# Two-layer block: bidirectional state-space scan, differential and grouped-query attention

A Trainium2 kernel in Tile, and a series of changes to it. Each change is traced through the code, then its result is given.

The Python code first records every operation in a `Plan`, where `record` derives `op.preds` from overlapping boxes of each buffer and from finished matmul groups in a PSUM tile. `schedule` then chooses an order under the slot counts in `SIZES`, and `emit` writes the operations in that order, making each tile when it is first used. In each of two layers, `ssm_steps` scans 128-token chunks in both directions while `weave` interleaves `diff_steps`, and `gqa_steps` computes grouped-query attention. Projections split fp32 operands into high and low `F32R` parts and sum three products in PSUM. Branch results go through `y_d` in DRAM to a sigmoid-gated sum, followed by residual and normalization stages.

## The inputs

The reference program's inputs, by name, type and shape:

~~~text
x: float32 [1, 256, 1024]
c: float32 [1, 1024]
ctx: float32 [1, 256, 1024]
c_ctx: float32 [1024]
ada_w: float32 [2, 1024, 6144]
ada_b: float32 [2, 6144]
w_in: float32 [2, 1024, 12864]
b_gate: float32 [2, 3072]
ssm_conv_w: float32 [2, 5, 3072]
ssm_conv_b: float32 [2, 3072]
ssm_dt_bias: float32 [2, 2, 32]
ssm_a_log: float32 [2, 2, 32]
ssm_d: float32 [2, 32]
ssm_norm_w: float32 [2, 2048]
w_ssm_out: float32 [2, 2048, 1024]
gqa_q_norm: float32 [2, 128]
gqa_k_norm: float32 [2, 128]
w_gqa_out: float32 [2, 1024, 1024]
diff_lambda: float32 [2, 4, 64]
diff_norm_w: float32 [2, 128]
w_diff_out: float32 [2, 1024, 1024]
w_o: float32 [2, 1024, 1024]
ln1_g: float32 [2, 1024]
ln1_b: float32 [2, 1024]
ffn_w_in: float32 [2, 1024, 5632]
ffn_w_out: float32 [2, 2816, 1024]
ln2_g: float32 [2, 1024]
ln2_b: float32 [2, 1024]
~~~

## The kernel

This version passes the check below. Parts that the changes do not touch are left out, as marked.

~~~python
import heapq
import math
import numpy as np
import concourse.bass as bass
import concourse.tile as tile
from concourse import mybir
F32 = mybir.dt.float32
F32R = mybir.dt.float32r
AF = mybir.ActivationFunctionType
ALU = mybir.AluOpType
AX = mybir.AxisListType
PSUM = bass.MemoryType.PSUM
DRAM = bass.MemoryType.DRAM
D = 1024
NT = 512
NL = 256
DEPTH = 2
KT = D // 128
GRID_W = 64
ROPE_THETA = 10000.0
EPS = 1e-6
HID = 2816
ALPHA = (2 * DEPTH) ** 0.25
O_Z, O_XS, O_B, O_C, O_DT = 0, 2048, 4096, 4608, 5120
O_GQ, O_GK, O_GV = 5184, 6208, 6464
O_DQ, O_DK, O_DV, O_GATE = 6720, 7744, 8768, 9792
C_ADAB, C_BG, C_CB, C_NW, C_G1, C_B1 = 0, 48, 72, 96, 112, 120
C_CW, C_G2, C_B2, C_DW, C_QN, C_KN, C_D = 128, 248, 256, 264, 265, 266, 267
NPAR = 283
NCONST = 6 * 128 + 4 * 256 + 2
SIZES = {"cst": 1, "w4": 10, "s2": 64, "s1": 18, "sh": 8, "misc": 4, "tiny": 40, "ps": 8}
SLOT = {"cst": NCONST, "w4": 1024, "s2": 512, "s1": 256, "sh": 128, "misc": 288, "tiny": 32, "ps": 512}
def host_constants():
    def tables(head_dim):
        d_axis = head_dim // 2
        inv = ROPE_THETA ** (-np.arange(0, d_axis, 2, dtype=np.float32) / np.float32(d_axis))
        inv = inv.astype(np.float32)
        t = np.arange(NL)
        r = (t // GRID_W).astype(np.float32)[:, None] * inv
        c = (t % GRID_W).astype(np.float32)[:, None] * inv
        ang = np.concatenate([r, r, c, c], axis=-1)
        reps = 128 // head_dim
        return (np.tile(np.cos(ang).T, (reps, 1)).astype(np.float32),
                np.tile(np.sin(ang).T, (reps, 1)).astype(np.float32))
    def rotation(head_dim):
        q = head_dim // 4
        m = np.zeros((128, 128), np.float32)
        for b in range(0, 128, 2 * q):
            for i in range(q):
                m[b + q + i, b + i] = -1.0
                m[b + i, b + q + i] = 1.0
        return m
# ... lines 53 to 62 left out
class View:
    __slots__ = ("buf", "ops", "shape", "box", "dims")
    def __init__(self, buf, ops, shape, box, dims):
        self.buf, self.ops, self.shape, self.box, self.dims = buf, ops, tuple(shape), box, dims
    def _with(self, op, shape, dims=None):
        return View(self.buf, self.ops + (op,), shape, self.box, dims)
# ... lines 69 to 87 left out
    def rearrange(self, pattern, **sizes):
        lhs, rhs = pattern.split("->")
        def parse(t):
            out, group = [], None
            for w in t.replace("(", " ( ").replace(")", " ) ").split():
                if w == "(":
                    group = []
                elif w == ")":
                    out.append(group)
                    group = None
                elif group is not None:
                    group.append(w)
                else:
                    out.append([w])
            return out
        size = dict(sizes)
        for names, d in zip(parse(lhs), self.shape):
            known = math.prod(size[n] for n in names if n in size)
            for n in names:
                if n not in size:
                    size[n] = d // known
        return self._with(("rearrange", pattern, sizes), [math.prod(size[n] for n in g) for g in parse(rhs)])
    def unsqueeze(self, d):
        s = list(self.shape)
        s.insert(d, 1)
        return self._with(("unsqueeze", d), s)
    def to_broadcast(self, shape):
        return self._with(("to_broadcast", shape), shape)
    def bitcast(self, dt):
        return self._with(("bitcast", dt), self.shape, self.dims)
    def real(self):
        ap = self.buf.ap
        for op in self.ops:
            if op[0] == "idx":
                ap = ap[op[1]]
            elif op[0] == "rearrange":
                ap = ap.rearrange(op[1], **op[2])
            else:
                ap = getattr(ap, op[0])(op[1])
        return ap
# ... lines 128 to 130 left out
    def __init__(self, cls, shape, dt, tag, cap):
        self.cls, self.shape, self.dt, self.tag, self.cap = cls, shape, dt, tag, cap
        self.first = self.last = None
        self.left, self.held, self.ap = 0, False, None
        self.writes, self.reads, self.groups = [], [], []
def _overlap(a, b):
    return all(x0 < y1 and y0 < x1 for (x0, x1), (y0, y1) in zip(a, b))
def _covers(a, b):
    return all(x0 <= y0 and y1 <= x1 for (x0, x1), (y0, y1) in zip(a, b))
class Op:
    __slots__ = ("eng", "fn", "args", "kw", "dur", "preds", "succs", "bufs", "need", "ready", "start", "end", "nbytes",
                 "prio", "chain")
class Plan:
    def __init__(self, sizes):
        self.sizes = sizes
        self.ops, self.bufs = [], []
        self.shift = 0
        self.vector, self.scalar = _Eng(self, "DVE", "vector"), _Eng(self, "Act", "scalar")
        self.tensor, self.gpsimd = _Eng(self, "PE", "tensor"), _Eng(self, "Pool", "gpsimd")
        self.sync = _Eng(self, "SP", "sync")
    def tile(self, cls, shape, dt, tag=None, cap=None):
        b = Buf(cls, list(shape), dt, tag, cap)
        b.seq = len(self.bufs)
        self.bufs.append(b)
        return View(b, (), shape, tuple((0, s) for s in shape), list(range(len(shape))))
    @staticmethod
    def free(v):
        return math.prod(v.shape[1:])
    def cost(self, eng, fn, out, ins, kw):
        n = self.free(out) if isinstance(out, View) else 0
        src = ins[0] if ins else None
        sp = lambda v: isinstance(v, View) and v.buf.cls == "ps"
        if eng == "PE":
            if fn == "transpose":
                return 20 + src.shape[0] * 0.68
            rhs, m = ins[1], ins[0].shape[-1]
            n = self.free(rhs)
            if rhs.buf.dt == F32R:
                return n / 2.4 + 2 if n >= 256 else 4 * n / 2.4
            c = 4 * n / 2.4 + 4
            return c * 0.28 if m <= 32 else c * 0.6 if m <= 64 else max(c, 20)
        if eng == "DVE":
            if fn == "reciprocal":
                return 60 + 6.4 * n
            if fn == "tensor_reduce":
                return 70 + 1.04 * self.free(src)
            if fn in ("tensor_scalar", "tensor_copy", "memset"):
                slow = sp(out) or sp(src)
                return 65 + (1.04 if slow else 0.52) * n
            return 70 + 1.04 * n
        if eng == "Act":
            ptr = sum(isinstance(kw.get(k), View) for k in ("bias", "scale"))
            if fn == "mul":
                ptr = sum(isinstance(v, View) for v in ins[1:])
            return 0.833 * n + (51 if sp(src) else 92) + 93 * ptr
        return 70 + 2.1 * n
    def record(self, eng, fn, args, kw):
        op = Op()
        op.eng, op.fn, op.args, op.kw = eng, fn, args, kw
        outs, ins = [], []
        rest = list(args)
        if "out" in kw:
            outs.append(kw["out"])
        else:
            outs.append(rest.pop(0))
        if "accum_out" in kw:
            outs.append(kw["accum_out"])
        ins = rest + [v for k, v in kw.items() if k not in ("out", "accum_out")]
        k = len(self.ops)
        op.nbytes = 0
        if fn == "dma_start":
            v = kw["out"] if isinstance(kw["out"], View) else kw["in_"]
            op.nbytes = 4 * math.prod(v.shape)
            op.dur = 60
        else:
            op.dur = self.cost(eng, fn, outs[0], [v for v in ins if isinstance(v, View)], kw)
        preds, bufs = set(), []
        for v in ins:
            if isinstance(v, View):
                b = v.buf
                preds.update(j for x, j in b.writes if _overlap(x, v.box))
                b.reads.append((v.box, k))
                bufs.append(b)
        for v in outs:
            if isinstance(v, View):
                b = v.buf
                preds.update(j for x, j in b.writes if _overlap(x, v.box))
                preds.update(j for x, j in b.reads if _overlap(x, v.box))
                b.writes = [w for w in b.writes if not _covers(v.box, w[0])] + [(v.box, k)]
                b.reads = [w for w in b.reads if not _covers(v.box, w[0])]
                bufs.append(b)
        if eng == "PE" and kw.get("start", True):
            v = outs[0]
            a, z = v.box[0]
            preds.update(j for x, y, j in v.buf.groups if x < z and a < y)
            v.buf.groups = [w for w in v.buf.groups if not (a <= w[0] and w[1] <= z)]
        if eng == "PE" and kw.get("stop", True):
            outs[0].buf.groups.append((*outs[0].box[0], k))
        preds.discard(k)
        op.preds = preds
        op.bufs = list(dict.fromkeys(bufs))
        for b in op.bufs:
            if b.first is None:
                b.first = k
            b.last = k
            b.left += 1
        op.prio = k + self.shift
        self.ops.append(op)
    def schedule(self):
# ... lines 240 to 275 left out
        def allowed(b):
            if used[b.cls] >= self.sizes[b.cls]:
                return False
            if b.cap:
                key = (b.cls, b.tag)
                if count.get(key, 0) >= b.cap or fifo[key][-1] is not b:
                    return False
            if b.first > cur:
                seg = load[b.cls][cur:b.first]
                if seg.size and seg.max() + 1 > self.sizes[b.cls]:
                    return False
            return True
        def take(b):
            b.held = True
            used[b.cls] += 1
            load[b.cls][0:b.first] += 1
            if b.cap:
                key = (b.cls, b.tag)
                count[key] = count.get(key, 0) + 1
                fifo[key].pop()
        def drop(b):
            used[b.cls] -= 1
            load[b.cls][0:b.last + 1] -= 1
            if b.cap:
                count[(b.cls, b.tag)] -= 1
        left = n
        while left:
            while wait and wait[0][0] <= t:
                k = heapq.heappop(wait)[1]
                heapq.heappush(ready[ops[k].eng], (ops[k].prio, k))
# ... lines 306 to 375 left out
    def emit(self, nc, order, make_tile):
        def real(v):
            if isinstance(v, View):
                if v.buf.ap is None:
                    v.buf.ap = make_tile(v.buf)
                return v.real()
            return v
        attr = {"PE": nc.tensor, "DVE": nc.vector, "Act": nc.scalar, "Pool": nc.gpsimd, "SP": nc.sync}
        for k in order:
            op = self.ops[k]
            getattr(attr[op.eng], op.fn)(*[real(v) for v in op.args], **{a: real(v) for a, v in op.kw.items()})
class _Eng:
    def __init__(self, plan, eng, name):
        self._plan, self._eng = plan, eng
    def __getattr__(self, fn):
        return lambda *args, **kw: self._plan.record(self._eng, fn, args, kw)
def trunk(tc, x, c, cx, c_ctx, ada_w, ada_b, w_in, b_gate, conv_w, conv_b, dt_bias, a_log, ssm_d, norm_w,
# ... lines 393 to 395 left out
    V, A, T, G, S = plan.vector, plan.scalar, plan.tensor, plan.gpsimd, plan.sync
    def t2(n=512, dt=F32, tag=None, cap=None):
        return plan.tile("s2", [128, n], dt, tag, cap)
    def t1(n=256, dt=F32, tag=None, cap=None):
        return plan.tile("s1", [128, n], dt, tag, cap)
    def th(n=128, tag=None, cap=None):
        return plan.tile("sh", [128, n], F32, tag, cap)
    def tiny(n, p=128):
        return plan.tile("tiny", [p, n], F32)
    def psum(tag=None, cap=None):
        return plan.tile("ps", [128, 512], F32, tag, cap)
    def psd():
        return psum("d", 4)
    def dram(shape):
        return plan.tile("dram", shape, F32)
    cst = plan.tile("cst", [128, NCONST], F32)
# ... lines 412 to 417 left out
    def transpose(o, i):
        T.transpose(o, i, ident[:i.shape[0], :i.shape[0]])
    def load_raw(src, kt, cols):
        raw = plan.tile("w4", [128, kt, cols], F32, "raw", 4)
        S.dma_start(out=raw, in_=src.rearrange("(k p) c -> p k c", p=128))
        return raw
    def load_w(src, kt, cols):
        raw = load_raw(src, kt, cols)
        wh = plan.tile("w4", [128, kt, cols], F32R, "wh", 4)
        wl = plan.tile("w4", [128, kt, cols], F32R, "wl", 4)
        A.copy(wh, raw)
        V.tensor_sub(wl, raw, wh.bitcast(F32))
        return wh, wl
    def dense(ps, w, kn, xs, first=True, last=True, c0=0, cols=128):
        wh, wl = w
        s = slice(c0, c0 + cols)
        for k in range(kn):
            xh, xl = xs(k)
            T.matmul(ps, wh[:, k, s], xh, start=first and k == 0, stop=False)
            T.matmul(ps, wh[:, k, s], xl, start=False, stop=False)
            T.matmul(ps, wl[:, k, s], xh, start=False, stop=last and k == kn - 1)
    def split(h, l, src):
        A.copy(h, src)
        V.tensor_sub(l, src, h.bitcast(F32))
    def sigmoid(o, src, bias=0.0):
        A.activation(o, src, AF.Exp, scale=-1.0, bias=bias)
        A.activation(o, o, AF.Ln, bias=1.0)
        A.activation(o, o, AF.Exp, scale=-1.0)
    def rsqrt(o, src, n):
        A.activation(o, src, AF.Ln, bias=eps, scale=1.0 / n)
        A.activation(o, o, AF.Exp, scale=-0.5)
    def mm3(ps, ah, al, bh, bl, start, stop):
        T.matmul(ps, ah, bh, start=start, stop=False)
        T.matmul(ps, ah, bl, start=False, stop=False)
        T.matmul(ps, al, bh, start=False, stop=stop)
# ... lines 453 to 468 left out
    def load_params(i):
# ... lines 470 to 489 left out
        p = plan.tile("misc", [128, NPAR], F32)
# ... lines 491 to 515 left out
    def make_ada(i, cc):
        if i not in ada:
            ada[i] = plan.tile("misc", [128, 48, 2], F32)
# ... lines 519 to 534 left out
    def mod_cols(i, m, gb):
        t = plan.tile("tiny", [128, 2, 2, KT], F32)
# ... lines 537 to 548 left out
    def alpha_cols(i, g0, b0):
        t = plan.tile("tiny", [128, 2, KT], F32)
        V.tensor_scalar(t[:, 0, :], par[i][:, g0:g0 + 8], ALPHA, None, ALU.mult)
        V.tensor_scalar(t[:, 1, :], par[i][:, b0:b0 + 8], ALPHA, None, ALU.mult)
        return t
# ... lines 554 to 580 left out
    for i in range(DEPTH):
        need_ctx = i < DEPTH - 1
        T0 = 0 if need_ctx else NL
        TN = NT - T0
        P, W = par[i], w_in[i]
# ... lines 586 to 589 left out
        def xcols(a, b):
            return lambda k: (xT[k][0][:, a:b], xT[k][1][:, a:b])
        def proj(col, a, cols=128, halves=False):
            w = load_w(W[:, col:col + cols], KT, cols)
            ps = psd()
            if halves and a == 0:
                dense(ps[0:cols, 0:256], w, KT, xcols(0, 256), cols=cols)
                dense(ps[0:cols, 256:512], w, KT, xcols(256, 512), cols=cols)
            else:
                dense(ps[0:cols, 0:NT - a], w, KT, xcols(a, NT), cols=cols)
            return ps
# ... lines 601 to 603 left out
        tok = lambda: plan.tile("s1", [128, 4, 64], F32)
        adt_tok, dt_tok, f_tok, nf_tok, wdec, etot = [tok() for _ in range(6)]
        def do_dt():
# ... lines 607 to 617 left out
            for k in (15, 13, 11, 9, 7, 5, 3):
                V.scalar_tensor_tensor(pl, pl, 1.0 / k, e, ALU.add, ALU.mult)
            V.scalar_tensor_tensor(pl, pl, 1.0, z, ALU.add, ALU.mult)
            V.scalar_tensor_tensor(xx, pl, 2.0, xx, ALU.mult, ALU.add)
            V.tensor_scalar(pl, xx, nega[i][:, 0:1], -1.0, ALU.mult, ALU.mult)
            ps2 = psum()
            for cc in range(4):
                transpose(ps2[:, cc * 64:cc * 64 + 64], pl[:, cc * 128:(cc + 1) * 128])
                transpose(ps2[:, 256 + cc * 64:320 + cc * 64], xx[:, cc * 128:(cc + 1) * 128])
            V.tensor_copy(fl(adt_tok), ps2[:, 0:256])
            A.copy(fl(dt_tok), ps2[:, 256:512])
            ps3 = psum()
            for cc in range(4):
                s = slice(cc * 128, (cc + 1) * 128)
                T.matmul(ps3[0:32, s], adt_tok[:, cc, 0:32], up, start=True, stop=True)
                T.matmul(ps3[32:64, s], adt_tok[:, cc, 32:64], lo, start=True, stop=True, tile_position=(0, 32))
            fT = t2()[0:64]
            V.tensor_copy(fT, ps3[0:64])
            G.dma_start(out=f_d, in_=fT)
            ps4 = psum()
            for cc in range(4):
                transpose(ps4[:, cc * 64:cc * 64 + 64], fT[:, cc * 128:(cc + 1) * 128])
            T.matmul(ps4[:, 256:512], ones, fl(adt_tok), start=True, stop=True)
            V.tensor_copy(fl(f_tok), ps4[:, 0:256])
            V.tensor_scalar(nf_tok, f_tok, -1.0, None, ALU.mult)
            A.activation(fl(etot), ps4[:, 256:512], AF.Exp)
            V.tensor_tensor(fl(wdec), ps4[:, 256:512], fl(f_tok), ALU.subtract)
            A.activation(fl(wdec), fl(wdec), AF.Exp)
            V.tensor_tensor(fl(wdec), fl(wdec), fl(dt_tok), ALU.mult)
        def conv(col, j, dst, a, halves=False):
            n = NT - a
            ps = proj(col, a, halves=halves)
            p3 = ps[:, 0:n].rearrange("p (s t) -> p s t", t=256)
            acc = t2(n)
            a3 = acc.rearrange("p (s t) -> p s t", t=256)
            wc = lambda k: P[:, C_CW + k * 24 + j:C_CW + k * 24 + j + 1]
            A.activation(acc, ps[:, 0:n], AF.Identity, scale=wc(2), bias=P[:, C_CB + j:C_CB + j + 1])
            for k in (0, 1, 3, 4):
                o = k - 2
                lo_, hi_ = max(0, -o), 256 - max(0, o)
                V.scalar_tensor_tensor(a3[:, :, lo_:hi_], p3[:, :, lo_ + o:hi_ + o], wc(k), a3[:, :, lo_:hi_],
                                       ALU.mult, ALU.add)
            sg = t2(n)
            sigmoid(sg, acc)
            V.tensor_tensor(dst[:, a:NT], sg, acc, ALU.mult)
        def ssm_steps():
            do_dt()
            yield
            for g in range(4):
                Bg, Cg = t2(), t2()
                conv(O_B + g * 128, 16 + g, Bg, 0, halves=(g == 0))
                yield
                conv(O_C + g * 128, 20 + g, Cg, T0, halves=(g == 0))
                yield
                xs = []
                for b in range(4):
                    xs.append(t2())
                    conv(O_XS + (g * 4 + b) * 128, g * 4 + b, xs[b], 0)
                    yield
                x_tok = {}
                for cc in range(4):
                    ps = psum()
                    for b in range(4):
                        transpose(ps[:, b * 128:(b + 1) * 128], xs[b][:, cc * 128:cc * 128 + 128])
                    x_tok[cc] = t2()
                    A.copy(x_tok[cc], ps)
                def chunk_state(cc, dr, Sp):
                    ps = psum()
                    transpose(ps[:, 0:128], Bg[:, cc * 128:cc * 128 + 128])
                    bt = th()
                    A.copy(bt, ps[:, 0:128])
                    xw = t2()
                    hs = slice(dr * 32 + g * 8, dr * 32 + g * 8 + 8)
                    V.tensor_tensor(h8(xw), h8(x_tok[cc]), wdec[:, cc, hs].unsqueeze(2).to_broadcast([128, 8, 64]),
                                    ALU.mult)
                    ps2 = psum()
                    T.matmul(ps2, bt, xw, start=True, stop=True)
                    s = t2()
                    if Sp is None:
                        A.copy(s, ps2)
                    else:
                        V.tensor_tensor(h8(s), h8(Sp), etot[:, cc, hs].unsqueeze(2).to_broadcast([128, 8, 64]),
                                        ALU.mult)
                        V.tensor_tensor(s, s, ps2, ALU.add)
                    return s
                Sf, Sb = {0: None}, {1: None}
                Sf[1] = chunk_state(0, 0, None)
                Sb[0] = chunk_state(1, 1, None)
                yield
                Sf[2] = chunk_state(1, 0, Sf[1])
                Sb[3] = chunk_state(0, 1, Sb[0])
                yield
                Sf[3] = chunk_state(2, 0, Sf[2])
                Sb[2] = chunk_state(3, 1, Sb[3])
                yield
                for cc in (range(4) if need_ctx else (2, 3)):
                    ts_ = slice(cc * 128, cc * 128 + 128)
                    psc = psum()
                    T.matmul(psc[:, 0:128], Bg[:, ts_], Cg[:, ts_], start=True, stop=True)
                    cbU, cbL = th(), th()
                    V.tensor_tensor(cbU, psc[:, 0:128], up, ALU.mult)
                    V.tensor_tensor(cbL, psc[:, 0:128], lo, ALU.mult)
                    yps = psum()
                    for hf in range(2):
                        h0 = g * 8 + hf * 4
                        fr, rb = t2(tag="row", cap=6), t2(tag="row", cap=6)
                        for dr, o in ((0, fr), (1, rb)):
                            src = f_d[dr * 32 + h0:dr * 32 + h0 + 4, ts_].unsqueeze(0).to_broadcast([128, 4, 128])
                            G.dma_start(out=h4(o), in_=src)
                        e, gm = t2(), t2()
                        for q in range(4):
                            h = h0 + q
                            qs = slice(q * 128, q * 128 + 128)
                            A.activation(e[:, qs], fr[:, qs], AF.Identity, bias=nf_tok[:, cc, h:h + 1])
                            V.scalar_tensor_tensor(e[:, qs], rb[:, qs], f_tok[:, cc, 32 + h:33 + h], e[:, qs],
                                                   ALU.subtract, ALU.min)
                        A.activation(e, e, AF.Exp)
                        for q in range(4):
                            h = h0 + q
                            qs = slice(q * 128, q * 128 + 128)
                            A.mul(gm[:, qs], cbL, dt_tok[:, cc, 32 + h:33 + h])
                            V.scalar_tensor_tensor(gm[:, qs], cbU, dt_tok[:, cc, h:h + 1], gm[:, qs],
                                                   ALU.mult, ALU.add)
                        V.tensor_tensor(e, e, gm, ALU.mult)
                        terms = [(x_tok[cc], e)]
                        cb3 = Cg[:, ts_].unsqueeze(1).to_broadcast([128, 4, 128])
                        for Sp, row in ((Sf[cc], fr), (Sb[cc], rb)):
                            if Sp is None:
                                continue
                            A.activation(row, row, AF.Exp)
                            V.tensor_tensor(h4(row), h4(row), cb3, ALU.mult)
                            terms.append((Sp, row))
                        for b in range(2):
                            for ti, (st, mv) in enumerate(terms):
                                for pr in range(2):
# ... lines 753 to 755 left out
                                    T.matmul(yps[64 * pr:64 * pr + 64, bs:bs + 128],
                                             st[:, hl * 64:hl * 64 + 64], mv[:, q * 128:(q + 1) * 128],
                                             start=(ti == 0), stop=(ti == len(terms) - 1),
                                             tile_position=(0, 64 * pr))
                        yield
                    for b in range(4):
                        j = g * 4 + b
                        V.scalar_tensor_tensor(xs[b][:, ts_], xs[b][:, ts_], P[:, C_D + j:C_D + j + 1],
                                               yps[:, b * 128:(b + 1) * 128], ALU.mult, ALU.add)
                ssum = t2(TN)
                for b in range(4):
                    ps = proj(O_Z + (g * 4 + b) * 128, T0)
                    u = t2(TN)
                    sigmoid(u, ps[:, 0:TN])
# ... lines 770 to 774 left out
                    else:
                        sq = t2(TN)
                        A.activation(sq, yb, AF.Square)
                        V.tensor_tensor(ssum, ssum, sq, ALU.add)
                    yield
                psm = psum()
                T.matmul(psm[:, 0:TN], ones, ssum, start=True, stop=True)
                rstd = t2(TN)
                rsqrt(rstd, psm[:, 0:TN], 512)
                for b in range(4):
                    j = g * 4 + b
                    yb = xs[b][:, T0:]
                    V.scalar_tensor_tensor(yb, yb, P[:, C_NW + j:C_NW + j + 1], rstd, ALU.mult, ALU.mult)
                    G.dma_start(out=y_d[j, :, 0:TN], in_=yb)
                yield
        sc_d, sc_g = 64 ** -0.5, 128 ** -0.5
        def rope(dst_h, dst_l, src, cos, sin, rot, evict):
            t = src
            if evict:
                t = t1()
                A.copy(t, src)
            ps = psum()
            T.matmul(ps[:, 0:256], rot, t, start=True, stop=True)
            o, o2 = t1(), t1()
            V.tensor_tensor(o, t, cos, ALU.mult)
            V.tensor_tensor(o2, ps[:, 0:256], sin, ALU.mult)
            V.tensor_tensor(o, o, o2, ALU.add)
            split(dst_h, dst_l, o)
        def values(col):
            ps = proj(col, 0)
            vt = t2()
            A.copy(vt, ps)
            ps2 = psum()
            for kt in range(4):
                transpose(ps2[:, kt * 128:(kt + 1) * 128], vt[:, kt * 128:(kt + 1) * 128])
            vh, vl = t2(512, F32R), t2(512, F32R)
            split(vh, vl, ps2)
            return vh, vl
        def pt_tiles(nk):
            return [[t2(512, F32R) for _ in range(nk // 256)] for _ in range(2)]
        def to_keys(p, pt, nk, half):
            ps = psum()
            for kt in range(nk // 128):
                transpose(ps[:, kt * 128:(kt + 1) * 128], p[:, kt * 128:(kt + 1) * 128])
            for m in range(nk // 256):
                view = lambda a: a.rearrange("p (k q) -> p k q", k=2)[:, :, half * 128:half * 128 + 128]
                src = ps[:, m * 256:(m + 1) * 256].rearrange("p (k q) -> p k q", q=128)
                split(view(pt[0][m]), view(pt[1][m]), src)
        def pv_mm(v, pt, nk):
            ps = psum()
            n = nk // 128
            for kt in range(n):
                ks = slice(kt * 128, (kt + 1) * 128)
                cs = slice((kt % 2) * 256, (kt % 2) * 256 + 256)
                mm3(ps[:, 0:256], v[0][:, ks], v[1][:, ks], pt[0][kt // 2][:, cs], pt[1][kt // 2][:, cs],
                    kt == 0, kt == n - 1)
            return ps
        def diff_steps():
            for hd in range(8):
                qk = []
                for col, a in ((O_DQ, T0), (O_DK, 0)):
                    n = NT - a
                    ps = proj(col + hd * 128, a)
                    h, l = t2(n, F32R), t2(n, F32R)
                    if n == NT:
                        split(h[:, 0:256], l[:, 0:256], ps[:, 0:256])
                    rope(h[:, n - 256:n], l[:, n - 256:n], ps[:, n - 256:n], cosd, sind, rotd, True)
                    qk.append((h, l))
                    yield
                (qh, ql), (kh, kl) = qk
                v = values(O_DV + hd * 128)
                yield
                for (t0, nk) in groups:
                    pt = pt_tiles(nk)
                    for half in range(2):
                        qs = slice(t0 - T0 + half * 128, t0 - T0 + half * 128 + 128)
                        p2 = [t2(nk), t2(nk)]
                        st = tiny(8)
                        Sj = [psum()[:, 0:nk], psum()[:, 0:nk]]
                        for k, (qa, ka) in enumerate(((qh, kh), (qh, kl), (ql, kh))):
                            for j in range(2):
                                r = slice(64 * j, 64 * j + 64)
                                T.matmul(Sj[j], qa[r, qs], ka[r, 0:nk], start=(k == 0), stop=(k == 2))
                        for j in range(2):
                            V.tensor_reduce(st[:, j:j + 1], Sj[j], AX.X, ALU.max)
                            V.tensor_scalar(st[:, 2 + j:3 + j], st[:, j:j + 1], -sc_d, None, ALU.mult)
                            A.activation(p2[j], Sj[j], AF.Exp, scale=sc_d, bias=st[:, 2 + j:3 + j],
                                         accum_out=st[:, 4 + j:5 + j])
                        V.reciprocal(st[:, 6:8], st[:, 4:6])
                        V.tensor_tensor(st[:, 7:8], st[:, 7:8], lam[i], ALU.mult)
                        V.tensor_scalar(p2[0], p2[0], st[:, 6:7], None, ALU.mult)
                        V.scalar_tensor_tensor(p2[0], p2[1], st[:, 7:8], p2[0], ALU.mult, ALU.add)
                        to_keys(p2[0], pt, nk, half)
                        if half == 0:
                            yield
                    ps = pv_mm(v, pt, nk)
                    sq = t1()
                    A.activation(sq, ps[:, 0:256], AF.Square)
                    psm = psum()
                    T.matmul(psm[:, 0:256], ones, sq, start=True, stop=True)
                    rs = t1()
                    rsqrt(rs, psm[:, 0:256], 128)
                    V.scalar_tensor_tensor(rs, ps[:, 0:256], P[:, C_DW:C_DW + 1], rs, ALU.mult, ALU.mult)
                    G.dma_start(out=y_d[16 + hd, :, t0 - T0:t0 - T0 + 256], in_=rs)
                    yield
        def normed(ps, n, wcol, h, l):
            sq = t2(n)
            A.activation(sq, ps[:, 0:n], AF.Square)
            psm = psum()
            T.matmul(psm[:, 0:n], ones, sq, start=True, stop=True)
            rsqrt(sq, psm[:, 0:n], 128)
            V.scalar_tensor_tensor(sq, ps[:, 0:n], P[:, wcol:wcol + 1], sq, ALU.mult, ALU.mult)
            if n == NT:
                split(h[:, 0:256], l[:, 0:256], sq[:, 0:256])
            rope(h[:, n - 256:n], l[:, n - 256:n], sq[:, n - 256:n], cosg, sing, rotg, False)
        def gqa_steps():
            for e in range(2):
                ps = proj(O_GK + e * 128, 0)
                kh, kl = t2(512, F32R), t2(512, F32R)
                normed(ps, NT, C_KN, kh, kl)
                v = values(O_GV + e * 128)
                yield
                for hq in range(e * 4, e * 4 + 4):
                    ps = proj(O_GQ + hq * 128, T0)
                    qh, ql = t2(TN, F32R), t2(TN, F32R)
                    normed(ps, TN, C_QN, qh, ql)
                    yield
                    for (t0, nk) in groups:
                        pt = pt_tiles(nk)
                        for half in range(2):
                            qs = slice(t0 - T0 + half * 128, t0 - T0 + half * 128 + 128)
                            p = t2(nk)
                            st = tiny(8)
                            Sp = psum()[:, 0:nk]
                            mm3(Sp, qh[:, qs], ql[:, qs], kh[:, 0:nk], kl[:, 0:nk], True, True)
                            V.tensor_reduce(st[:, 0:1], Sp, AX.X, ALU.max)
                            V.tensor_scalar(st[:, 1:2], st[:, 0:1], -sc_g, None, ALU.mult)
                            A.activation(p, Sp, AF.Exp, scale=sc_g, bias=st[:, 1:2], accum_out=st[:, 2:3])
                            V.reciprocal(st[:, 3:4], st[:, 2:3])
                            V.tensor_scalar(p, p, st[:, 3:4], None, ALU.mult)
                            to_keys(p, pt, nk, half)
                        ps = pv_mm(v, pt, nk)
                        yo = t1()
                        A.copy(yo, ps[:, 0:256])
                        G.dma_start(out=y_d[24 + hq, :, t0 - T0:t0 - T0 + 256], in_=yo)
                        yield
        def ada_steps():
            if i == 0:
                for cc in range(4, 12):
                    make_ada(0, cc)
                    yield
        def weave(ga, na, gb, nb):
            done = 0
            for k, _ in enumerate(ga):
                while done * na < (k + 1) * nb:
                    next(gb, None)
                    done += 1
                yield
            for _ in gb:
                yield
        def side():
            yield from weave(diff_steps(), 8 * (3 + 2 * len(groups)), ada_steps(), 8)
        ns = 1 + 4 * (6 + 3 + 2 * (4 if need_ctx else 2) + 5)
        for _ in weave(ssm_steps(), ns, side(), 8 * (3 + 2 * len(groups))):
# ... lines 939 to 943 left out
        for b, y0, yn, w_src in ((0, 0, 16, w_ssm_out), (2, 16, 8, w_diff_out), (1, 24, 8, w_gqa_out)):
# ... lines 945 to 951 left out
            for d in range(KT):
                ps = proj(O_GATE + b * D + d * 128, T0)
                t = t2(TN)
                sigmoid(t, ps[:, 0:TN], P[:, C_BG + b * 8 + d:C_BG + b * 8 + d + 1])
                ps = psd()
                for k0 in range(0, yn, 8):
                    w = load_w(w_src[i][k0 * 128:(k0 + 8) * 128, d * 128:(d + 1) * 128], KT, 128)
                    dense(ps[:, 0:TN], w, KT, lambda k: y[k0 + k], first=(k0 == 0), last=(k0 + 8 == yn))
                if b == 0:
                    V.tensor_tensor(m[d], t, ps[:, 0:TN], ALU.mult)
                else:
                    V.tensor_tensor(t, t, ps[:, 0:TN], ALU.mult)
                    V.tensor_tensor(m[d], m[d], t, ALU.add)
                if b == 1:
                    split(mm[d][0], mm[d][1], m[d])
        def layer_norm(rt, t0):
            s = slice(t0 - T0, t0 - T0 + 256)
            acc = t1()
            V.tensor_tensor(acc, rt[0][:, s], rt[1][:, s], ALU.add)
            for d in range(2, KT):
                V.tensor_tensor(acc, acc, rt[d][:, s], ALU.add)
            psm, psv = psum(), psum()
            T.matmul(psm[:, 0:256], ones, acc, start=True, stop=True)
            for d in range(KT):
                V.scalar_tensor_tensor(rt[d][:, s], psm[:, 0:256], -1.0 / D, rt[d][:, s], ALU.mult, ALU.add)
                sq = t1()
                A.activation(sq, rt[d][:, s], AF.Square)
                T.matmul(psv[:, 0:256], ones, sq, start=(d == 0), stop=(d == KT - 1))
            rs = t1()
            rsqrt(rs, psv[:, 0:256], D)
            return rs
        def resid(rt, d, ps, xa, gm, first):
            for (t0, r) in segs:
                s = slice(t0 - T0, t0 - T0 + 256)
                V.scalar_tensor_tensor(rt[d][:, s], ps[:, s], ada[i][:, gm * 8 + d, r:r + 1],
                                       xa[:, s] if first else rt[d][:, s], ALU.mult, ALU.add)
        def load_xa(src, d):
            xa = t2(TN, tag="xa", cap=3)
            S.dma_start(out=xa, in_=src[d, :, T0:])
            return xa
        def next_stream(rt, rs, t0, r, d, mc, ac, xn, x0, xd):
            s = slice(t0 - T0, t0 - T0 + 256)
            o = slice(t0 - x0, t0 - x0 + 256)
            v = t1()
            V.scalar_tensor_tensor(v, rt[d][:, s], mc[:, 0, r, d:d + 1], rs, ALU.mult, ALU.mult)
            A.activation(xn[d][0][:, o], v, AF.Identity, bias=mc[:, 1, r, d:d + 1])
            V.scalar_tensor_tensor(xn[d][1][:, o], v, mc[:, 1, r, d:d + 1], xn[d][0][:, o].bitcast(F32),
                                   ALU.add, ALU.subtract)
        def next_resid(rt, rs, t0, d, ac, xd):
            s = slice(t0 - T0, t0 - T0 + 256)
            xo = t1()
            V.tensor_tensor(xo, rt[d][:, s], rs, ALU.mult)
            A.activation(xo, xo, AF.Identity, scale=ac[:, 0, d:d + 1], bias=ac[:, 1, d:d + 1])
            G.dma_start(out=xd[d, :, t0:t0 + 256], in_=xo)
        def norm_stage(rt, mc, ac, x0):
# ... lines 1007 to 1086 left out
    for cls, n in SIZES.items():
        p = tc.tile_pool(name=cls, bufs=n, space=PSUM) if cls == "ps" else tc.tile_pool(name=cls, bufs=n)
        pools[cls] = p.__enter__()
        stack.append(p)
    dp = tc.tile_pool(name="dram", bufs=1, space=DRAM)
    pools["dram"] = dp.__enter__()
    stack.append(dp)
    def make_tile(b):
        if b.cls == "dram":
            return pools["dram"].tile(b.shape, b.dt, name=f"dram{b.seq}")
        return pools[b.cls].tile(b.shape, b.dt, name=f"{b.cls}_{b.seq}", tag=b.cls)
# ... lines 1098 to 1103 left out
_INS = ['x', 'c', 'ctx', 'c_ctx', 'ada_w', 'ada_b', 'w_in', 'b_gate', 'ssm_conv_w', 'ssm_conv_b',
# ... lines 1105 to 1107 left out
_OUT = ((1, 256, 1024), 'float32')
def kernel(**inputs):
# ... lines 1110 to 1116 left out
    for name, a in host.items():
        a = _np.ascontiguousarray(a)
        arrays[f"in_{name}_dram"] = a
        args.append(nc.dram_tensor(f"in_{name}_dram", a.shape, mybir.dt.from_np(a.dtype), kind="ExternalInput").ap())
    dt = mybir.dt.from_np(_np.dtype(_OUT[1]))
    args.append(nc.dram_tensor("out_0_dram", _OUT[0], dt, kind="ExternalOutput").ap())
# ... lines 1123 to 1127 left out
~~~

## The check

Each version is built for the chip and then run in the instruction-level simulator with its race detector on. The run must end, and the outputs must be finite and agree with the reference within bounds. A version can fail by a data race (a PSUM bank conflict among them), a semaphore race, a deadlock, NaN or inf, wrong values, a read of memory that it has not written, or a refusal by the build. The simulator fills memory that was never written with NaN and refuses most reads of bytes that still belong to an earlier tile. Tile gives a tile its slot at its first write; tiles of one tag take their slots in the order in which the code first writes them, while other ready work may be reordered; a deadlock over slots is found when the kernel is built.

## Change 1, to the kernel above

~~~diff
--- before.py
+++ after.py
@@ -892,7 +892,8 @@
                 ps = proj(O_GK + e * 128, 0)
                 kh, kl = t2(512, F32R), t2(512, F32R)
                 normed(ps, NT, C_KN, kh, kl)
-                v = values(O_GV + e * 128)
+                if e == 0:
+                    v = values(O_GV)
                 yield
                 for hq in range(e * 4, e * 4 + 4):
                     ps = proj(O_GQ + hq * 128, T0)
~~~

In `gqa_steps`, `values` is now called only when `e` is 0, with column `O_GV`, and the `v` it returns is also used when `e` is 1. Two things are to be checked: whether the `v` that `pv_mm` reads at `e` equal to 1 holds that key head's own value columns, and whether `vh` and `vl` can keep their `s2` slots until their last read.

`values` opens with `ps = proj(col, 0)`, and `proj` defaults to `cols=128`, so one call yields 128 columns. `O_GV` is 6464 and `O_DQ` is 6720: columns 6464 to 6591 belong to key head 0, and 6592 to 6719 to key head 1. The call is now made only at `e` equal to 0. At `e` equal to 1, `kh` and `kl` still come from `O_GK + e * 128`, but `pv_mm(v, pt, nk)` receives no head index and slices `v[0][:, ks]` by `kt` alone. Columns 6592 to 6719 are never projected, and the softmax of key head 1 weights the values of key head 0.

`vh` and `vl` take two of the 64 `s2` slots. `record` sets `b.last = k` at each access, so both stay live until the last `pv_mm` at `e` equal to 1. Those reads find written, finite data.

Query heads 4 to 7 store the products through `G.dma_start(out=y_d[24 + hq, :, t0 - T0:t0 - T0 + 256], in_=yo)`. Four of the eight heads are wrong in each layer, so the output is finite but wrong.

Verdict: it gives wrong values.

Result: the version gave wrong values.

~~~text
output 0 (1, 256, 1024): relative error 1.570e-01 (under 2e-2 is asked for); farthest at (0, 8, 67): 0.3002397418022156 for 1.6565173864364624
~~~

## Change 2, to the kernel above

~~~diff
--- before.py
+++ after.py
@@ -681,11 +681,13 @@
                         transpose(ps[:, b * 128:(b + 1) * 128], xs[b][:, cc * 128:cc * 128 + 128])
                     x_tok[cc] = t2()
                     A.copy(x_tok[cc], ps)
+                ps = psum()
+                bts = t2()
+                for cc in range(4):
+                    transpose(ps[:, cc * 128:cc * 128 + 128], Bg[:, cc * 128:cc * 128 + 128])
+                A.copy(bts, ps)
                 def chunk_state(cc, dr, Sp):
-                    ps = psum()
-                    transpose(ps[:, 0:128], Bg[:, cc * 128:cc * 128 + 128])
-                    bt = th()
-                    A.copy(bt, ps[:, 0:128])
+                    bt = bts[:, cc * 128:cc * 128 + 128]
                     xw = t2()
                     hs = slice(dr * 32 + g * 8, dr * 32 + g * 8 + 8)
                     V.tensor_tensor(h8(xw), h8(x_tok[cc]), wdec[:, cc, hs].unsqueeze(2).to_broadcast([128, 8, 64]),
~~~

The transposes of `Bg` move out of `chunk_state` into one PSUM tile per group, copied once into `bts`, from which `bt` becomes a slice. Two things are to be checked: whether the `bts` slice read for each `cc` is the transpose of that chunk of `Bg`, and whether the `s2` and `ps` slots suffice with `bts` live until the last `chunk_state`.

For each `cc`, the new loop writes the transpose of `Bg[:, cc * 128:cc * 128 + 128]` into the same columns of `ps`, and `bt` takes the same columns of `bts`. Four blocks of 128 fp32 fill 512 columns, one bank. The PSUM page of the Trainium skill says that a starting write clears bits and not data, and none of these blocks accumulates, so the earlier blocks survive. `A.copy(bts, ps)` reads the whole box and so has all four transposes among its `preds`. Every `chunk_state` call, with `cc` 0, 1, 1, 0, 2 and 3, finds its own chunk.

For the slots, take the layer with context. At the last call, `Bg`, `Cg`, four `xs`, four `x_tok`, five earlier states, `xw`, `s` and `bts` make 18 `s2` tiles at most. The later `cc` loop holds the same ten, six states and `fr`, `rb`, `e`, `gm`, which is 20, and `bts` is dead by then. The peak of the scan does not rise. In `ps`, one tile serves the six calls and ends at its copy.

Verdict: it passes the check.

Result: the version passed the check.

## Change 3, on top of change 2

~~~diff
--- before.py
+++ after.py
@@ -20,6 +20,7 @@
 ROPE_THETA = 10000.0
 EPS = 1e-6
 HID = 2816
+BIG, TINY = 3e38, 1e-37
 ALPHA = (2 * DEPTH) ** 0.25
 O_Z, O_XS, O_B, O_C, O_DT = 0, 2048, 4096, 4608, 5120
 O_GQ, O_GK, O_GV = 5184, 6208, 6464
@@ -162,7 +163,7 @@
         sp = lambda v: isinstance(v, View) and v.buf.cls == "ps"
         if eng == "PE":
             if fn == "transpose":
-                return 20 + src.shape[0] * 0.68
+                return 20 + src.shape[0] * 0.77
             rhs, m = ins[1], ins[0].shape[-1]
             n = self.free(rhs)
             if rhs.buf.dt == F32R:
@@ -170,18 +171,20 @@
             c = 4 * n / 2.4 + 4
             return c * 0.28 if m <= 32 else c * 0.6 if m <= 64 else max(c, 20)
         if eng == "DVE":
+            ptr = 62 * sum(isinstance(v, View) and self.free(v) == 1 for v in ins[1:]) if n > 1 else 0
             if fn == "reciprocal":
                 return 60 + 6.4 * n
             if fn == "tensor_reduce":
                 return 70 + 1.04 * self.free(src)
             if fn in ("tensor_scalar", "tensor_copy", "memset"):
                 slow = sp(out) or sp(src)
-                return 65 + (1.04 if slow else 0.52) * n
-            return 70 + 1.04 * n
+                return 65 + (1.04 if slow else 0.52) * n + ptr
+            return 70 + 1.04 * n + ptr
         if eng == "Act":
             ptr = sum(isinstance(kw.get(k), View) for k in ("bias", "scale"))
             if fn == "mul":
                 ptr = sum(isinstance(v, View) for v in ins[1:])
+            ptr += "accum_out" in kw
             return 0.833 * n + (51 if sp(src) else 92) + 93 * ptr
         return 70 + 2.1 * n
     def record(self, eng, fn, args, kw):
@@ -803,15 +806,21 @@
             V.tensor_tensor(o, o, o2, ALU.add)
             split(dst_h, dst_l, o)
         def values(col):
-            ps = proj(col, 0)
-            vt = t2()
-            A.copy(vt, ps)
-            ps2 = psum()
-            for kt in range(4):
-                transpose(ps2[:, kt * 128:(kt + 1) * 128], vt[:, kt * 128:(kt + 1) * 128])
-            vh, vl = t2(512, F32R), t2(512, F32R)
-            split(vh, vl, ps2)
-            return vh, vl
+            ws = [load_w(W[k0 * 128:(k0 + 4) * 128, col:col + 256], 4, 256) for k0 in (0, 4)]
+            out = []
+            for m in range(2):
+                ps = psd()
+                for t in (2 * m, 2 * m + 1):
+                    o = ps[:, (t % 2) * 256:(t % 2) * 256 + 256]
+                    ts_ = slice(t * 128, t * 128 + 128)
+                    for k in range(KT):
+                        wh, wl = ws[k // 4]
+                        mm3(o, xT[k][0][:, ts_], xT[k][1][:, ts_], wh[:, k % 4, :], wl[:, k % 4, :],
+                            k == 0, k == KT - 1)
+                vh, vl = t2(512, F32R), t2(512, F32R)
+                split(vh, vl, ps)
+                out.append((vh, vl))
+            return out
         def pt_tiles(nk):
             return [[t2(512, F32R) for _ in range(nk // 256)] for _ in range(2)]
         def to_keys(p, pt, nk, half):
@@ -822,13 +831,14 @@
                 view = lambda a: a.rearrange("p (k q) -> p k q", k=2)[:, :, half * 128:half * 128 + 128]
                 src = ps[:, m * 256:(m + 1) * 256].rearrange("p (k q) -> p k q", q=128)
                 split(view(pt[0][m]), view(pt[1][m]), src)
-        def pv_mm(v, pt, nk):
+        def pv_mm(v, e, pt, nk):
             ps = psum()
             n = nk // 128
             for kt in range(n):
-                ks = slice(kt * 128, (kt + 1) * 128)
+                vh, vl = v[kt // 2]
+                ks = slice((kt % 2) * 256 + e * 128, (kt % 2) * 256 + e * 128 + 128)
                 cs = slice((kt % 2) * 256, (kt % 2) * 256 + 256)
-                mm3(ps[:, 0:256], v[0][:, ks], v[1][:, ks], pt[0][kt // 2][:, cs], pt[1][kt // 2][:, cs],
+                mm3(ps[:, 0:256], vh[:, ks], vl[:, ks], pt[0][kt // 2][:, cs], pt[1][kt // 2][:, cs],
                     kt == 0, kt == n - 1)
             return ps
         def diff_steps():
@@ -844,8 +854,9 @@
                     qk.append((h, l))
                     yield
                 (qh, ql), (kh, kl) = qk
-                v = values(O_DV + hd * 128)
-                yield
+                if hd % 2 == 0:
+                    v = values(O_DV + hd * 128)
+                    yield
                 for (t0, nk) in groups:
                     pt = pt_tiles(nk)
                     for half in range(2):
@@ -869,7 +880,7 @@
                         to_keys(p2[0], pt, nk, half)
                         if half == 0:
                             yield
-                    ps = pv_mm(v, pt, nk)
+                    ps = pv_mm(v, hd % 2, pt, nk)
                     sq = t1()
                     A.activation(sq, ps[:, 0:256], AF.Square)
                     psm = psum()
@@ -894,7 +905,8 @@
                 ps = proj(O_GK + e * 128, 0)
                 kh, kl = t2(512, F32R), t2(512, F32R)
                 normed(ps, NT, C_KN, kh, kl)
-                v = values(O_GV + e * 128)
+                if e == 0:
+                    v = values(O_GV)
                 yield
                 for hq in range(e * 4, e * 4 + 4):
                     ps = proj(O_GQ + hq * 128, T0)
@@ -915,7 +927,7 @@
                             V.reciprocal(st[:, 3:4], st[:, 2:3])
                             V.tensor_scalar(p, p, st[:, 3:4], None, ALU.mult)
                             to_keys(p, pt, nk, half)
-                        ps = pv_mm(v, pt, nk)
+                        ps = pv_mm(v, e, pt, nk)
                         yo = t1()
                         A.copy(yo, ps[:, 0:256])
                         G.dma_start(out=y_d[24 + hq, :, t0 - T0:t0 - T0 + 256], in_=yo)
@@ -978,9 +990,14 @@
                 V.scalar_tensor_tensor(rt[d][:, s], psm[:, 0:256], -1.0 / D, rt[d][:, s], ALU.mult, ALU.add)
                 sq = t1()
                 A.activation(sq, rt[d][:, s], AF.Square)
-                T.matmul(psv[:, 0:256], ones, sq, start=(d == 0), stop=(d == KT - 1))
+                g = 32 * (d % 4)
+                T.matmul(psv[g:g + 32, 0:256], ones[:, 0:32], sq, start=(d < 4), stop=(d >= 4), tile_position=(0, g))
+            part = t1()
+            A.copy(part, psv[:, 0:256])
+            pst = psum()
+            T.matmul(pst[:, 0:256], ones, part, start=True, stop=True)
             rs = t1()
-            rsqrt(rs, psv[:, 0:256], D)
+            rsqrt(rs, pst[:, 0:256], 32 * D)
             return rs
         def resid(rt, d, ps, xa, gm, first):
             for (t0, r) in segs:
~~~

`values` now projects 256 columns token-major for two heads, `pv_mm` selects one by `e`, `layer_norm` sums squares in four column tiles, and cost estimates change. Two things are to be checked: whether `pv_mm` reads the right keys and head from `v` in every `diff_steps` and `gqa_steps` iteration, and whether `psv`, `part` and `pst` yield exactly the sum that `32 * D` normalizes.

For token block `t`, `values` writes `o` at column `(t % 2) * 256` of the tile for `m`, with `xT[k][0][:, ts_]` stationary, so tokens lie on partitions. `pv_mm` reads `v[kt // 2]` at `(kt % 2) * 256 + e * 128`, which is key block `kt` and head `e` of the pair. `diff_steps` fills `v` at even `hd` from `O_DV + hd * 128` and passes `hd % 2`. `gqa_steps` fills it once at `O_GV`, whose 256 columns end at `O_DQ`, and passes `e`. Within a bank, the second group's start waits through `v.buf.groups` for the first group's stop.

In `psv`, `d` and `d + 4` share column tile `g`, and only `d < 4` starts. The Trainium skill's PSUM page confines that clear to the quadrants written, so four groups can be open in one bank. Each quadrant repeats its two-term sum on 32 rows, and the copy into `part` waits for all eight matmuls. Summing 128 rows with `ones` gives 32 times the sum over eight `d`, and `rsqrt(rs, pst[:, 0:256], 32 * D)` divides out exactly that 32 along with `D`.

Verdict: it passes the check.

Result: the version passed the check.

## Change 4, on top of change 3

~~~diff
--- before.py
+++ after.py
@@ -642,7 +642,9 @@
                 transpose(ps4[:, cc * 64:cc * 64 + 64], fT[:, cc * 128:(cc + 1) * 128])
             T.matmul(ps4[:, 256:512], ones, fl(adt_tok), start=True, stop=True)
             V.tensor_copy(fl(f_tok), ps4[:, 0:256])
-            V.tensor_scalar(nf_tok, f_tok, -1.0, None, ALU.mult)
+            V.tensor_scalar(nf_tok, dt_tok, TINY, None, ALU.max)
+            A.activation(fl(nf_tok), fl(nf_tok), AF.Ln)
+            V.tensor_tensor(nf_tok, nf_tok, f_tok, ALU.subtract)
             A.activation(fl(etot), ps4[:, 256:512], AF.Exp)
             V.tensor_tensor(fl(wdec), ps4[:, 256:512], fl(f_tok), ALU.subtract)
             A.activation(fl(wdec), fl(wdec), AF.Exp)
@@ -729,21 +731,14 @@
                         for dr, o in ((0, fr), (1, rb)):
                             src = f_d[dr * 32 + h0:dr * 32 + h0 + 4, ts_].unsqueeze(0).to_broadcast([128, 4, 128])
                             G.dma_start(out=h4(o), in_=src)
-                        e, gm = t2(), t2()
-                        for q in range(4):
-                            h = h0 + q
-                            qs = slice(q * 128, q * 128 + 128)
-                            A.activation(e[:, qs], fr[:, qs], AF.Identity, bias=nf_tok[:, cc, h:h + 1])
-                            V.scalar_tensor_tensor(e[:, qs], rb[:, qs], f_tok[:, cc, 32 + h:33 + h], e[:, qs],
-                                                   ALU.subtract, ALU.min)
-                        A.activation(e, e, AF.Exp)
-                        for q in range(4):
-                            h = h0 + q
-                            qs = slice(q * 128, q * 128 + 128)
-                            A.mul(gm[:, qs], cbL, dt_tok[:, cc, 32 + h:33 + h])
-                            V.scalar_tensor_tensor(gm[:, qs], cbU, dt_tok[:, cc, h:h + 1], gm[:, qs],
-                                                   ALU.mult, ALU.add)
-                        V.tensor_tensor(e, e, gm, ALU.mult)
+                        e, eb = t2(), t2()
+                        for o, d0, row, cb in ((e, h0, fr, cbU), (eb, 32 + h0, rb, cbL)):
+                            for q in range(4):
+                                qs = slice(q * 128, q * 128 + 128)
+                                A.activation(o[:, qs], row[:, qs], AF.Exp, bias=nf_tok[:, cc, d0 + q:d0 + q + 1])
+                            V.scalar_tensor_tensor(h4(o), h4(o), BIG, cb.unsqueeze(1).to_broadcast([128, 4, 128]),
+                                                   ALU.min, ALU.mult)
+                        V.tensor_tensor(e, e, eb, ALU.add)
                         terms = [(x_tok[cc], e)]
                         cb3 = Cg[:, ts_].unsqueeze(1).to_broadcast([128, 4, 128])
                         for Sp, row in ((Sf[cc], fr), (Sb[cc], rb)):
~~~

`nf_tok` now carries the logarithm of `dt_tok` minus `f_tok`, and two separate exponentials `e` and `eb`, clamped by `BIG` and multiplied by `cbU` and `cbL`, are added. Two things are to be checked: whether every masked entry becomes a finite zero even where the exponential overflows, and whether `nf_tok` at `d0 + q` gives each direction its own decay and step, including tiny `dt_tok`.

`A.activation(o[:, qs], row[:, qs], AF.Exp, bias=nf_tok[:, cc, d0 + q:d0 + q + 1])` takes the exponential of f at the target token, minus f at the source token, plus the logarithm of the step. f accumulates `pl`, which carries the factor `-1.0`. In the kept half the difference is zero or negative. In the half that `cbU` or `cbL` masks, it is the positive sum of all steps between the two tokens, up to 127 in a chunk. An fp32 exponential overflows past about 88.7, an average of 0.7 per step, and no printed line bounds the sum. The version it starts from took `ALU.min` of both directions before its Exp, which kept the exponent at or below zero.

Here `ALU.min` with `BIG` reads `o` only after Exp has written it, so `o` already holds infinity, which the check refuses. By arithmetic alone the later minimum would give 3e38 and the zero mask 0, but the infinity already stands in `o` before they run.

At the second place, `h0 + q` and `32 + h0 + q` select each direction's columns, and `TINY` keeps the logarithm at or above about -85.2. The indices and tiny steps are sound.

Verdict: it produces NaN or inf.

Result: the version produced NaN or inf.

~~~text
NonfiniteError: dt.float32@s2_294_949_set+256:[[512, 128], [1, 128]]_acted has 2258 nonfinite elements, 13.78173828125%
~~~

## Change 5, on top of change 3

~~~diff
--- before.py
+++ after.py
@@ -20,7 +20,6 @@
 ROPE_THETA = 10000.0
 EPS = 1e-6
 HID = 2816
-BIG, TINY = 3e38, 1e-37
 ALPHA = (2 * DEPTH) ** 0.25
 O_Z, O_XS, O_B, O_C, O_DT = 0, 2048, 4096, 4608, 5120
 O_GQ, O_GK, O_GV = 5184, 6208, 6464
@@ -905,8 +904,7 @@
                 ps = proj(O_GK + e * 128, 0)
                 kh, kl = t2(512, F32R), t2(512, F32R)
                 normed(ps, NT, C_KN, kh, kl)
-                if e == 0:
-                    v = values(O_GV)
+                v = values(O_GV + e * 128)
                 yield
                 for hq in range(e * 4, e * 4 + 4):
                     ps = proj(O_GQ + hq * 128, T0)
~~~

`gqa_steps` now calls `values(O_GV + e * 128)` for each `e` instead of once, and the constants `BIG` and `TINY` are deleted. Two things are to be checked: whether the columns that `pv_mm` selects with `e` from each `v` are the value columns of key head `e`, and whether the second call's weight and `s2` tiles get slots while earlier ones are in use.

`values` loads `W[k0 * 128:(k0 + 4) * 128, col:col + 256]`, so each call projects 256 columns, and `pv_mm` picks columns `e * 128` to `e * 128 + 127` within each 256-column token block. At `e` equal to 0, `col` is 6464 and the slice is 6464 to 6591, key head 0. At `e` equal to 1, `col` is 6592 and the projection spans 6592 to 6847. The slice then adds another 128 and reads 6720 to 6847. `O_DQ` is 6720, so these are the query columns of the first differential head. The offset of `e` is applied twice, and columns 6592 to 6719 are projected but never read for key head 1.

A call makes two tiles each of tags `raw`, `wh` and `wl`, under caps of 4 and 10 `w4` slots. The first call's four `s2` tiles have their last read in the `e` equal to 0 loop, recorded before the second call. Slots suffice.

The data are written and finite, so `pv_mm` runs to its end. Query heads 4 to 7 send wrong products to `y_d` in both layers, and the output values are wrong.

Verdict: it gives wrong values.

Result: the version gave wrong values.

~~~text
output 0 (1, 256, 1024): relative error 1.581e-01 (under 2e-2 is asked for); farthest at (0, 157, 32): 0.45328813791275024 for -1.4575819969177246
~~~

## Change 6, on top of change 3

~~~diff
--- before.py
+++ after.py
@@ -20,7 +20,6 @@
 ROPE_THETA = 10000.0
 EPS = 1e-6
 HID = 2816
-BIG, TINY = 3e38, 1e-37
 ALPHA = (2 * DEPTH) ** 0.25
 O_Z, O_XS, O_B, O_C, O_DT = 0, 2048, 4096, 4608, 5120
 O_GQ, O_GK, O_GV = 5184, 6208, 6464
@@ -178,13 +177,12 @@
                 return 70 + 1.04 * self.free(src)
             if fn in ("tensor_scalar", "tensor_copy", "memset"):
                 slow = sp(out) or sp(src)
-                return 65 + (1.04 if slow else 0.52) * n + ptr
-            return 70 + 1.04 * n + ptr
+                return 65 + (1.04 if slow else 0.52) * n
+            return 70 + 1.04 * n
         if eng == "Act":
             ptr = sum(isinstance(kw.get(k), View) for k in ("bias", "scale"))
             if fn == "mul":
                 ptr = sum(isinstance(v, View) for v in ins[1:])
-            ptr += "accum_out" in kw
             return 0.833 * n + (51 if sp(src) else 92) + 93 * ptr
         return 70 + 2.1 * n
     def record(self, eng, fn, args, kw):
~~~

The cost model drops its extra terms for per-partition scalar operands on DVE and for `accum_out` on Act, and the constants `BIG` and `TINY` are deleted. Two things are to be checked: whether the order that `schedule` derives from the new `op.dur` values still lets every tile get its slot without deadlock, and whether `op.preds` preserves every data dependence and PSUM group under that order.

In `cost`, two DVE returns lose `+ ptr`, and Act loses `ptr += "accum_out" in kw`. `ptr` is still assigned on both engines, so no return misses a name, and no line reads `BIG` or `TINY`. Only `op.dur` changes. `allowed` consults `used`, `count`, `fifo` and `load`, none of which holds a duration. It refuses a 65th `s2` tile or a ninth `ps` tile. It also refuses a tile ahead of its turn when `seg.max() + 1 > self.sizes[b.cls]` between `cur` and `b.first`. Room for tiles of earlier recorded operations is thus kept under any durations, and the slot limits hold.

`op.preds` is filled in `record`, before scheduling, from boxes and matmul groups: a read takes overlapping writes, and a write takes overlapping writes and reads. A starting matmul adds every finished entry of `v.buf.groups` on its partitions, so in `yps` the groups at `b` equal to 1 start after the stops at `b` equal to 0. The TensorE page of the Trainium skill has matmuls complete in program order. The dependence sets are identical, and a different order among independent operations computes the same sums.

Verdict: it passes the check.

Result: the version passed the check.
